# A change to a kernel

A Trainium2 kernel in Tile. Each change is traced through the code before it is run; then its result is given, and at the end why.

## The inputs

From the reference program:

~~~python
D_MODEL = 1024
BATCH = 1
SEQ = 512
DEPTH = 2
CTX_LEN = 256
GRID_W = 64
HEAD_DIM = 64
ATTN_WIDTH = D_MODEL // 2
SGU_WIDTH = D_MODEL // 4
FOURIER_WIDTH = D_MODEL // 4
MIX_WIDTH = ATTN_WIDTH + SGU_WIDTH + FOURIER_WIDTH
N_Q_HEADS = ATTN_WIDTH // HEAD_DIM
N_KV_HEADS = N_Q_HEADS // 4
KV_WIDTH = N_KV_HEADS * HEAD_DIM
SGU_HEAD_DIM = 64
N_SGU_HEADS = SGU_WIDTH // SGU_HEAD_DIM
FOURIER_GROUP_DIM = 64
N_FOURIER_GROUPS = FOURIER_WIDTH // FOURIER_GROUP_DIM
IN_WIDTH = ATTN_WIDTH + 2 * KV_WIDTH + 2 * SGU_WIDTH + FOURIER_WIDTH
Q_END = ATTN_WIDTH
K_END = Q_END + KV_WIDTH
V_END = K_END + KV_WIDTH
U_END = V_END + SGU_WIDTH
G_END = U_END + SGU_WIDTH
WINDOW = 128
BLOCK = 128
CHUNK = 128
D_FF = 4 * D_MODEL
ROPE_THETA = 10000.0
EPS = 1e-6
NEG_INF = -1e30
kernel_name = "hymba_style_hybrid_dit_block"
_drawn_inputs = setup_inputs
def setup_inputs(seed: int = 0) -> dict:
    key = jax.random.key(seed)
    ks = jax.random.split(key, 24)
    f32 = jnp.float32
    nrm = lambda k, shape, s: jax.random.normal(k, shape, f32) * s
    gain = lambda k, shape: 1.0 + 0.05 * jax.random.normal(k, shape, f32)
    return {
        "x": nrm(ks[0], (BATCH, SEQ, D_MODEL), 1.0),
        "c": nrm(ks[1], (BATCH, D_MODEL), 1.0),
        "ctx": nrm(ks[2], (BATCH, CTX_LEN, D_MODEL), 1.0),
        "c_ctx": nrm(ks[3], (D_MODEL,), 1.0),
        "w_ada": nrm(ks[4], (DEPTH, D_MODEL, 6 * D_MODEL), 0.5 * D_MODEL ** -0.5),
        "b_ada": nrm(ks[5], (DEPTH, 6 * D_MODEL), 0.02),
        "g_pre_mix": gain(ks[6], (DEPTH, D_MODEL)),
        "w_in": nrm(ks[7], (DEPTH, D_MODEL, IN_WIDTH), D_MODEL ** -0.5),
        "sink": nrm(ks[8], (DEPTH, N_Q_HEADS), 0.5),
        "w_sgu": nrm(ks[9], (DEPTH, N_SGU_HEADS, CHUNK, CHUNK), 0.5 * CHUNK ** -0.5),
        "b_sgu": gain(ks[10], (DEPTH, N_SGU_HEADS, CHUNK)),
        "g_sgu": gain(ks[11], (DEPTH, N_SGU_HEADS, SGU_HEAD_DIM)),
        "g_mix": gain(ks[12], (DEPTH, MIX_WIDTH)),
        "w_out": nrm(ks[13], (DEPTH, MIX_WIDTH, D_MODEL), MIX_WIDTH ** -0.5),
        "g_post_mix": gain(ks[14], (DEPTH, D_MODEL)),
        "g_pre_ff": gain(ks[15], (DEPTH, D_MODEL)),
        "w_ff1": nrm(ks[16], (DEPTH, D_MODEL, D_FF), D_MODEL ** -0.5),
        "w_ff2": nrm(ks[17], (DEPTH, D_FF, D_MODEL), D_FF ** -0.5),
        "g_post_ff": gain(ks[18], (DEPTH, D_MODEL)),
    }
def setup_inputs(seed=0):
    import zlib
    import numpy as np
    out = dict(_drawn_inputs(seed))
    spreads = {}
    factors = {'g_pre_mix': 2.949,
     'sink': 64.0,
     'b_sgu': 7.243,
     'g_sgu': 29.578,
     'g_mix': 2.936,
     'g_post_mix': 2.69,
     'g_post_ff': 2.784}
    for name, (base, spread) in spreads.items():
        noise = np.random.default_rng([zlib.crc32(name.encode()), seed]).standard_normal(out[name].shape)
        drawn = base * np.exp(spread * noise) if base else spread * noise
        out[name] = __import__('jax').numpy.asarray(drawn.astype(out[name].dtype))
    for name, factor in factors.items():
        out[name] = (out[name] * factor).astype(out[name].dtype)
    return out
~~~

## The kernel

This version passes the check below.

~~~python
import math
from contextlib import ExitStack
from functools import partial
import numpy as np
import concourse.bass as bass
import concourse.tile as tile
from concourse import mybir
from concourse._compat import with_exitstack
F32 = mybir.dt.float32
F32R = mybir.dt.float32r
BF16 = mybir.dt.bfloat16
AF = mybir.ActivationFunctionType
ALU = mybir.AluOpType
AX = mybir.AxisListType.X
P = 128
D = 1024
KD = D // P
SEQ = 512
CTX = 256
DEPTH = 2
D_FF = 4096
NH = 8
NKV = 2
HD = 64
EPS = 1e-6
NW = 8
HIGH = 100000
GELU_C = math.sqrt(2.0 / math.pi)
BLKS_X = [("x", i) for i in range(SEQ // P)]
BLKS_C = [("c", i) for i in range(CTX // P)]
MOD = {"x": 0, "c": 1}
def _bc(ap, n, axis):
    v = ap.unsqueeze(axis)
    shape = list(v.shape)
    shape[axis] = n
    return v.to_broadcast(shape)
@with_exitstack
def kernel_body(ctx: ExitStack, tc: tile.TileContext, a: dict, out: bass.AP):
    nc = tc.nc
    PSUM = bass.MemoryType.PSUM
    const = ctx.enter_context(tc.tile_pool(name="const", bufs=1))
    lay = ctx.enter_context(tc.tile_pool(name="lay", bufs=2))
    sm = ctx.enter_context(tc.tile_pool(name="sm", bufs=4))
    wp = ctx.enter_context(tc.tile_pool(name="wp", bufs=3))
    act = ctx.enter_context(tc.tile_pool(name="act", bufs=20))
    tmp = ctx.enter_context(tc.tile_pool(name="tmp", bufs=4))
    dram = ctx.enter_context(tc.tile_pool(name="dram", bufs=1, space=bass.MemoryType.DRAM))
    pps = ctx.enter_context(tc.tile_pool(name="pps", bufs=1, space=PSUM))
    def slot(shape, dt, name):
        return act.tile(shape, dt, name=name, tag="slot")
    def h1(shape, dt, name):
        return tmp.tile(shape, dt, name=name, tag="h1", bufs=2)
    def h2(shape, dt, name):
        return tmp.tile(shape, dt, name=name, tag="h2", bufs=2)
    def h3(shape, dt, name):
        return tmp.tile(shape, dt, name=name, tag="h3", bufs=2)
    def etile(shape, dt, name):
        return act.tile(shape, dt, name=name, tag="E", bufs=4)
    def ptile(shape, dt, name):
        return act.tile(shape, dt, name=name, tag="PT", bufs=2)
    def bank(tag, bufs):
        return lambda shape, name: pps.tile(shape, F32, name=name, tag=tag, bufs=bufs)
    def cycle(*allocs):
        state = [0]
        def alloc(shape, name):
            state[0] += 1
            return allocs[state[0] % len(allocs)](shape, name)
        return alloc
    S = bank("S", 3)
    F = bank("F", 3)
    T = bank("T", 1)
    V = bank("V", 1)
    TV = cycle(T, V)
    SF = cycle(S, F)
    def small(shape, name):
        return sm.tile(shape, F32, name=name, tag=name.split("_")[0])
    def load_const(name, shape, dt=F32, src=None, eng=None):
        t = const.tile(shape, dt, name=name)
        (eng or nc.sync).dma_start(t, a[name] if src is None else src)
        return t
    ident = load_const("ident", [P, P])
    rows = act.tile([32, D], F32, name="rows", tag="slot")
    rows2 = const.tile([32, P], F32, name="rows2")
    nc.gpsimd.memset(rows, 0.0)
    nc.gpsimd.memset(rows2, 0.0)
    for r0, n, src in (
        (0, 1, a["c"]),
        (1, 1, a["c_ctx"].rearrange("(o d) -> o d", o=1)),
        (2, 2, a["g_pre_mix"]),
        (4, 2, a["g_pre_ff"]),
        (6, 2, a["g_mix"]),
        (8, 12, a["b_ada"].rearrange("l (j d) -> (l j) d", d=D)),
    ):
        nc.sync.dma_start(rows[r0:r0 + n, :], src)
    nc.sync.dma_start(rows2[0:8, :], a["b_sgu"].rearrange("l h p -> (l h) p"))
    nhalf = const.tile([P, 8], F32, name="nhalf")
    nc.vector.memset(nhalf, -0.5)
    phalf = const.tile([P, 8], F32, name="phalf")
    nc.vector.memset(phalf, 0.5)
    ones = const.tile([P, 1], F32, name="ones")
    nc.vector.memset(ones, 1.0)
    cols = const.tile([P, KD, 32], F32, name="cols")
    for hf in range(2):
        ps = F([P, 4, 32], f"rowT{hf}")
        for k in range(4):
            kk = 4 * hf + k
            nc.tensor.transpose(ps[:, k], rows[:, kk * P:(kk + 1) * P], ident[:32, :32])
        nc.vector.tensor_copy(cols[:, 4 * hf:4 * hf + 4], ps)
    bsg = const.tile([P, 32], F32, name="bsg")
    ps = F([P, 32], "rowT2")
    nc.tensor.transpose(ps, rows2, ident[:32, :32])
    nc.vector.tensor_copy(bsg, ps)
    silu = const.tile([P, KD, 32], F32, name="silu")
    nc.vector.memset(silu, 0.0)
    th = const.tile([P, KD, 2], F32, name="th")
    nc.scalar.activation(th, cols[:, :, 0:2], AF.Tanh, scale=0.5)
    nc.vector.tensor_scalar(out=th, in0=th, scalar1=0.5, scalar2=0.5, op0=ALU.mult, op1=ALU.add)
    nc.vector.tensor_tensor(out=silu[:, :, 0:2], in0=th, in1=cols[:, :, 0:2], op=ALU.mult)
    identb = const.tile([P, P], BF16, name="identb")
    nc.vector.tensor_copy(identb, ident)
    mask = const.tile([P, 2, P], BF16, name="mask")
    nc.gpsimd.dma_start(mask, a["mask"])
    sinkb = const.tile([P, DEPTH * NH], F32, name="sinkb")
    nc.sync.dma_start(sinkb, a["sink"].rearrange("l h -> (l h)").rearrange("(o n) -> o n", o=1)
                      .to_broadcast([P, DEPTH * NH]))
    bd = const.tile([P, 2, 2, P], F32R, name="bd")
    nc.gpsimd.dma_start(bd, a["bd"])
    def split(hi, lo, src):
        nc.scalar.copy(hi, src)
        nc.vector.tensor_tensor(out=lo, in0=src, in1=hi.bitcast(F32), op=ALU.subtract)
    def power(o, i, scale, bias, expo):
        n = i.shape[-1]
        nc.gpsimd.tensor_scalar(out=o, in0=i, scalar1=scale, scalar2=bias, op0=ALU.mult, op1=ALU.add)
        e = nhalf[:, 0:n] if expo < 0 else phalf[:, 0:n]
        nc.gpsimd.tensor_tensor(out=o, in0=o, in1=e, op=ALU.pow)
    def sumsq(src, name, scale=1.0 / 32.0):
        ms = small([P, 1], f"ms_{name}")
        junk = h3(list(src.shape), BF16, f"junk_{name}")
        nc.scalar.activation(junk, src, AF.Square, scale=scale, accum_out=ms)
        return ms
    def wunit(src, shape, name, lo_eng=None):
        raw = wp.tile(shape, F32, name=f"raw_{name}", tag="raw", bufs=2)
        nc.sync.dma_start(raw, src)
        hi = wp.tile(shape, F32R, name=f"hi_{name}", tag="w", bufs=NW)
        lo = wp.tile(shape, F32R, name=f"lo_{name}", tag="w", bufs=NW)
        nc.scalar.copy(hi, raw)
        (lo_eng or nc.vector).tensor_tensor(out=lo, in0=raw, in1=hi.bitcast(F32), op=ALU.subtract)
        return hi, lo
    modc = {}
    gates = {}
    COLQ = {0: 0, 1: 1, 3: 2, 4: 3}
    def ada_start(l):
        modc[l] = lay.tile([P, 4, KD, 2], F32, name=f"mod{l}", tag="mod")
    def ada_quad(l, q, alloc, alloct, wtile):
        ps = alloc([P, 256], f"ada{l}{q}")
        for k in range(KD):
            w = wtile([P, 4, 256], F32, f"wa{l}{q}{k}")
            nc.sync.dma_start(w, a["w_ada"][l, k * P:(k + 1) * P, q * D:(q + 1) * D]
                              .rearrange("p (g f) -> p g f", g=4))
            for g in range(4):
                nc.tensor.matmul(ps[32 * g:32 * g + 32, :], silu[:, k, :], w[:, g, :],
                                 start=(k == 0), stop=(k == KD - 1))
            yield
        row = tmp.tile([P, 256], F32, name=f"arow{l}{q}", tag="arow", bufs=1)
        nc.vector.tensor_copy(row, ps)
        if q in COLQ:
            pt = alloct([P, 2, P], f"adaT{l}{q}")
            for t in range(2):
                nc.tensor.transpose(pt[:, t], row[:, t * P:(t + 1) * P], ident)
            dst = modc[l][:, COLQ[q]]
            src = pt.rearrange("p t (g r) -> p t g r", r=32)
            dv = dst.rearrange("p (g t) r -> p t g r", t=2)
            bcol = cols[:, :, 8 + 6 * l + q].rearrange("p (g t) -> p t g", t=2)
            for r in range(2):
                nc.vector.tensor_tensor(out=dv[:, :, :, r], in0=src[:, :, :, r], in1=bcol, op=ALU.add)
            if q in (1, 4):
                gp = cols[:, :, (2 if q == 1 else 4) + l]
                for r in range(2):
                    nc.vector.scalar_tensor_tensor(out=dst[:, :, r], in0=dst[:, :, r], scalar=1.0,
                                                   in1=gp, op0=ALU.add, op1=ALU.mult)
        else:
            gpost = a["g_post_mix" if q == 2 else "g_post_ff"]
            br = h3([P, 2, 256], F32, f"br{l}{q}")
            nc.gpsimd.memset(br, 0.0)
            for r in range(2):
                for g in range(4):
                    p0 = 32 * g + r
                    nc.sync.dma_start(br[p0:p0 + 1, 0, :],
                                      a["b_ada"][l:l + 1, q * D + g * 256:q * D + (g + 1) * 256])
                    nc.sync.dma_start(br[p0:p0 + 1, 1, :], gpost[l:l + 1, g * 256:(g + 1) * 256])
            nc.gpsimd.tensor_tensor(out=row, in0=row, in1=br[:, 0], op=ALU.add)
            nc.gpsimd.tensor_tensor(out=row, in0=row, in1=br[:, 1], op=ALU.mult)
            for r, kind in enumerate("xc"):
                if kind == "c" and l == DEPTH - 1:
                    continue
                gd = dram.tile([1, D], F32, name=f"gate{l}{q}{r}")
                for g in range(4):
                    p0 = 32 * g + r
                    nc.sync.dma_start(gd[:, g * 256:(g + 1) * 256], row[p0:p0 + 1, :])
                gates[l, q, kind] = gd
    def wa(shape, dt, name):
        return wp.tile(shape, dt, name=name, tag="wa", bufs=2)
    def ada_rest(steps, alloc, alloct):
        for l, q in steps:
            yield from ada_quad(l, q, alloc, alloct, wa)
    def load_gate(l, q, kind):
        g = wp.tile([P, D], F32, name=f"G{l}{q}{kind}", tag="gate", bufs=1)
        nc.sync.dma_start(g, gates[l, q, kind].to_broadcast([P, D]))
        return g
    class Feat:
        def __init__(self, kind, name, whole):
            self.kind = kind
            self.whole = whole
            if not whole:
                self.t = [[slot([P, 4, 2, P], F32R, f"{name}{kind}{b}{h}") for h in range(2)]
                          for b in range(4 if kind == "x" else 2)]
            elif kind == "x":
                self.t = [slot([P, 2, SEQ], F32R, f"{name}x{k}") for k in range(KD)]
            else:
                self.t = [slot([P, 2, 2, CTX], F32R, f"{name}c{k}") for k in range(KD // 2)]
        def ap(self, k, hl, t0, n):
            if not self.whole:
                return self.t[t0 // P][k // 4][:, k % 4, hl, :]
            if self.kind == "x":
                return self.t[k][:, hl, t0:t0 + n]
            return self.t[k // 2][:, k % 2, hl, t0:t0 + n]
        def dest(self, k2, b0, i):
            if self.whole:
                k = 2 * k2 + i
                return self.ap(k, 0, b0 * P, 2 * P), self.ap(k, 1, b0 * P, 2 * P), (i, slice(None))
            t = self.t[b0 + i][k2 // 2]
            k = 2 * k2 % 4
            return t[:, k:k + 2, 0], t[:, k:k + 2, 1], (slice(None), slice(i * P, (i + 1) * P))
    def normed(xt, name):
        ms = sumsq(xt, f"pre{name}")
        r = small([P, 1], f"r_pre{name}")
        power(r, ms, 1.0, EPS, -0.5)
        xn = slot([P, D], F32, f"xn{name}")
        nc.vector.tensor_scalar(out=xn, in0=xt, scalar1=r, scalar2=None, op0=ALU.mult)
        return xn
    def modulate(xns, feat, b0, l, which, alloc):
        nm = f"{feat.kind}{b0}{l}{which}"
        A = modc[l][:, 2 * which + 1, :, MOD[feat.kind]]
        S = modc[l][:, 2 * which, :, MOD[feat.kind]]
        n = len(xns) * P
        for k2 in range(KD // 2):
            ps = alloc([P, 2, n], f"xT{nm}{k2}")
            for k in range(2):
                kk = 2 * k2 + k
                for i, xn in enumerate(xns):
                    nc.tensor.transpose(ps[:, k, i * P:(i + 1) * P], xn[:, kk * P:(kk + 1) * P], ident)
            v = h2([P, 2, n], F32, f"xv{nm}{k2}")
            for k in range(2):
                kk = 2 * k2 + k
                nc.scalar.activation(v[:, k], ps[:, k], AF.Identity, bias=S[:, kk:kk + 1], scale=A[:, kk:kk + 1])
            for i in range(2):
                hi, lo, (si, sj) = feat.dest(k2, b0, i)
                nc.gpsimd.tensor_scalar(out=hi, in0=v[:, si, sj], scalar1=1.0, scalar2=1.0,
                                        op0=ALU.mult, op1=ALU.mult)
                nc.vector.tensor_tensor(out=lo, in0=v[:, si, sj], in1=hi.bitcast(F32), op=ALU.subtract)
    later = []
    def flush():
        for f in later:
            f()
        later.clear()
    def in_group(l, nm, c0, c1, feats, consume, alloc, alloc2):
        n = c1 - c0
        kk = D // n
        units = [wunit(a["w_in"][l, u * kk * P:(u + 1) * kk * P, c0:c1].rearrange("(k p) f -> p k f", p=P),
                       [P, kk, n], f"in{l}{nm}{u}", (nc.gpsimd, nc.vector)[u % 2]) for u in range(KD // kk)]
        def project(kind, b):
            ps = alloc([P, n], f"pin{l}{nm}{kind}{b}")
            f = feats[kind]
            i = 0
            for k in range(KD):
                hi, lo = units[k // kk]
                for xh, w in ((0, hi), (0, lo), (1, hi)):
                    nc.tensor.matmul(ps, f.ap(k, xh, b * P, P), w[:, k % kk],
                                     start=(i == 0), stop=(i == 3 * KD - 1))
                    i += 1
            flush()
            consume(kind, b, ps, alloc2)
        return project
    def rotate(ps, rope, nh, which, b, name):
        o = h1([P, nh, HD], F32, f"ro{name}")
        t = h2([P, nh, HD], F32, f"rt{name}")
        v = ps.rearrange("p (h d) -> p h d", d=HD)
        cos = rope[:, 2 * which, b, :]
        sin = rope[:, 2 * which + 1, b, :].rearrange("p (c s f) -> p c s f", c=2, s=2)
        nc.vector.tensor_tensor(out=o, in0=v, in1=_bc(cos, nh, 1), op=ALU.mult)
        v5 = v.rearrange("p h (c s f) -> p h c s f", c=2, s=2)
        t5 = t.rearrange("p h (c s f) -> p h c s f", c=2, s=2)
        for s in range(2):
            nc.vector.tensor_tensor(out=t5[:, :, :, s], in0=v5[:, :, :, 1 - s],
                                    in1=_bc(sin[:, :, s], nh, 1), op=ALU.mult)
        nc.vector.tensor_tensor(out=o, in0=o, in1=t, op=ALU.add)
        return o
    xres = {("x", b): a["x"][0, b * P:(b + 1) * P, :] for b in range(4)}
    xres.update({("c", b): a["ctx"][0, b * P:(b + 1) * P, :] for b in range(2)})
    def load_x(key, name):
        t = wp.tile([P, D], F32, name=name, tag="xl", bufs=2)
        nc.sync.dma_start(t, xres[key])
        return t
    feats0 = {"c": Feat("c", "f00", False), "x": Feat("x", "f00", False)}
    xl0 = {}
    ada_start(0)
    for q in (0, 1):
        for _ in ada_quad(0, q, F, F, slot):
            pass
    for kind, b in (("c", 0), ("x", 0), ("x", 2)):
        xns = [normed(load_x((kind, b + i), f"xl0{kind}{b + i}"), f"0{kind}{b + i}") for i in range(2)]
        modulate(xns, feats0[kind], b, 0, 0, TV)
    def layer(l, feats):
        last = l == DEPTH - 1
        mixk = "x" if last else "cx"
        blocks = [kb for kb in BLKS_C + BLKS_X if kb[0] in mixk]
        gs = lay.tile([P, 256], F32, name=f"gs{l}", tag="gs", bufs=1)
        nc.sync.dma_start(gs, a["g_sgu"][l].rearrange("h d -> (h d)").rearrange("(o n) -> o n", o=1)
                          .to_broadcast([P, 256]))
        wsr = h1([P, 4, P], F32, f"wsr{l}")
        nc.sync.dma_start(wsr, a["w_sgu"][l].rearrange("h p q -> p h q"))
        wsT = lay.tile([P, 2, 4, P], F32R, name=f"wsT{l}", tag="wsT", bufs=1)
        ps = TV([P, 4, P], f"wsps{l}")
        for h in range(4):
            nc.tensor.transpose(ps[:, h], wsr[:, h], ident)
        split(wsT[:, 0], wsT[:, 1], ps)
        KTx = [slot([P, 2, SEQ], F32R, f"KTx{l}{j}") for j in range(NKV)]
        KTc = slot([P, NKV, 2, CTX], F32R, f"KTc{l}")
        Vx = slot([P, 4, NKV, 2, HD], F32R, f"Vx{l}")
        Vc = lay.tile([P, 2, NKV, 2, HD], F32R, name=f"Vc{l}", tag="Vc", bufs=1)
        VV = {"x": Vx, "c": Vc}
        Fm = {}
        def got_kv(kind, b, ps, alloc):
            nm = f"{l}{kind}{b}"
            if kind == "x":
                kr = rotate(ps[:, 0:128], ROPE[0], NKV, 1, b, f"k{nm}")
            else:
                kr = h1([P, NKV, HD], F32, f"kr{nm}")
                nc.vector.tensor_copy(kr, ps[:, 0:128].rearrange("p (h d) -> p h d", d=HD))
            ks = h3([P, NKV, 2, 2, HD], F32R, f"ks{nm}")
            krb = _bc(kr, 2, 2)
            split(ks[:, :, 0], ks[:, :, 1], krb)
            vv = ps[:, 128:256].rearrange("p (h d) -> p h d", d=HD)
            split(VV[kind][:, b, :, 0], VV[kind][:, b, :, 1], vv)
            def rest():
                pk = alloc([P, NKV, 2, P], f"pk{nm}")
                for j in range(NKV):
                    for hl in range(2):
                        nc.tensor.transpose(pk[:, j, hl], ks[:, j, hl].bitcast(F32).rearrange("p a d -> p (a d)"),
                                            ident)
                if kind == "x":
                    for j in range(NKV):
                        nc.scalar.copy(KTx[j][:, :, b * P:(b + 1) * P], pk[:, j])
                else:
                    nc.scalar.copy(KTc[:, :, :, b * P:(b + 1) * P], pk)
            later.append(rest)
        def got_f(kind, b, ps, alloc):
            if b % 2 == 0:
                Fm[kind, b // 2] = slot([P, 2, 2, 256], F32R, f"F{l}{kind}{b // 2}")
            f = Fm[kind, b // 2]
            split(f[:, b % 2, 0], f[:, b % 2, 1], ps)
        QT = {}
        ROPE = []
        def got_q(j, kind, b, ps, alloc):
            nm = f"{l}{kind}{b}{j}"
            if kind == "x":
                qr = rotate(ps, ROPE[0], 4, 0, b, f"q{nm}")
            else:
                qr = h1([P, 4, HD], F32, f"qr{nm}")
                nc.vector.tensor_scalar(out=qr, in0=ps.rearrange("p (h d) -> p h d", d=HD),
                                        scalar1=HD ** -0.5, scalar2=None, op0=ALU.mult)
            qs = h3([P, 4, 2, HD], F32R, f"qs{nm}")
            split(qs[:, :, 0], qs[:, :, 1], qr)
            def rest():
                if j == 0:
                    QT[kind, b] = slot([P, NH, P], F32R, f"QT{nm}")
                pq = alloc([P, 4, P], f"pq{nm}")
                for h in range(4):
                    nc.tensor.transpose(pq[:, h], qs[:, h].bitcast(F32).rearrange("p a d -> p (a d)"), ident)
                nc.scalar.copy(QT[kind, b][:, 4 * j:4 * j + 4], pq)
            later.append(rest)
        Msf = {}
        ugw = {}
        def gelu2(ps, out_, name):
            z2 = h1([P, 256], F32, f"z2{name}")
            nc.scalar.activation(z2, ps, AF.Square)
            nc.vector.tensor_scalar(out=z2, in0=z2, scalar1=0.044715, scalar2=1.0, op0=ALU.mult, op1=ALU.add)
            nc.vector.tensor_tensor(out=z2, in0=z2, in1=ps, op=ALU.mult)
            nc.scalar.activation(z2, z2, AF.Tanh, scale=GELU_C)
            nc.vector.scalar_tensor_tensor(out=out_, in0=z2, scalar=1.0, in1=ps, op0=ALU.add, op1=ALU.mult)
            return z2
        def got_u(kind, b, ps, alloc):
            s2 = tmp.tile([P, 256], F32, name=f"s2{l}{kind}{b}", tag="s2", bufs=4)
            gelu2(ps, s2, f"u{l}{kind}{b}")
            ugw[kind, b] = s2
        def got_g(kind, b, ps, alloc):
            nm = f"{l}{kind}{b}"
            w = h2([P, 256], F32, f"gv{nm}")
            sq = gelu2(ps, w, f"g{nm}").rearrange("p (h d) -> p h d", d=HD)
            w4 = w.rearrange("p (h d) -> p h d", d=HD)
            nc.scalar.activation(sq, w4, AF.Square)
            ss = small([P, 4], f"gss_{nm}")
            nc.vector.reduce_sum(out=ss, in_=sq, axis=AX)
            r4 = small([P, 4], f"gr_{nm}")
            power(r4, ss, 1.0 / HD, 4.0 * EPS, -0.5)
            nc.vector.tensor_tensor(out=w4, in0=w4, in1=_bc(r4, HD, 2), op=ALU.mult)
            nc.vector.tensor_tensor(out=w, in0=w, in1=gs, op=ALU.mult)
            vs = h3([P, 2, 256], F32R, f"vs{nm}")
            split(vs[:, 0], vs[:, 1], w)
            def rest():
                pm = alloc([P, 4, HD], f"pm{nm}")
                for h in range(4):
                    for i, (wh, vh) in enumerate(((0, 0), (0, 1), (1, 0))):
                        nc.tensor.matmul(pm[:, h], wsT[:, wh, h], vs[:, vh, h * HD:(h + 1) * HD],
                                         start=(i == 0), stop=(i == 2))
                s2 = ugw[kind, b]
                nc.vector.tensor_tensor(out=w4, in0=pm, in1=_bc(bsg[:, 4 * l:4 * l + 4], HD, 2), op=ALU.add)
                nc.vector.tensor_tensor(out=s2, in0=s2, in1=w, op=ALU.mult)
                ms = sumsq(s2, f"s{nm}", 1.0 / 16.0)
                rs = small([P, 1], f"rs_{nm}")
                power(rs, ms, 1.0, 4.0 * EPS, -0.5)
                ugw[kind, b] = (s2, rs)
            later.append(rest)
        ra, rf = {}, {}
        def gsplit(m, src, k):
            g = cols[:, k, 6 + l:7 + l]
            nc.scalar.activation(m[:, 0], src, AF.Copy, scale=g)
            nc.vector.scalar_tensor_tensor(out=m[:, 1], in0=src, scalar=g, in1=m[:, 0].bitcast(F32),
                                           op0=ALU.mult, op1=ALU.subtract)
        def finish_s(kind, msf, nb):
            rf_ = small([P, nb], f"rf_{l}{kind}")
            nc.gpsimd.tensor_tensor(out=rf_, in0=msf, in1=nhalf[:, 0:nb], op=ALU.pow)
            q = small([P, nb], f"fq_{l}{kind}")
            nc.gpsimd.tensor_tensor(out=q, in0=msf, in1=phalf[:, 0:nb], op=ALU.pow)
            for b in range(nb):
                rf[kind, b] = rf_[:, b:b + 1]
                s2, rs = ugw[kind, b]
                nc.vector.tensor_scalar(out=s2, in0=s2, scalar1=rs, scalar2=q[:, b:b + 1],
                                        op0=ALU.mult, op1=ALU.mult)
                pt = F([P, 2, P], f"sT{l}{kind}{b}")
                for j in range(2):
                    nc.tensor.transpose(pt[:, j], s2[:, j * P:(j + 1) * P], ident)
                m = Msf[kind, b]
                for j in range(2):
                    gsplit(m[:, j], pt[:, j], 4 + j)
        def fourier(kind):
            n_ = SEQ if kind == "x" else CTX
            nb = n_ // P
            H = n_ // 2
            tabs = []
            src = a["dft_x" if kind == "x" else "dft_c"]
            per = D // n_
            for u in range(nb // per if nb > per else 1):
                n = min(per, nb)
                pr = []
                for hl in range(2):
                    t = wp.tile([P, n, n_], F32R, name=f"dft{l}{kind}{u}{hl}", tag="w", bufs=NW)
                    nc.gpsimd.dma_start(t, src[hl, u * n * P:(u + 1) * n * P, :]
                                        .rearrange("(k p) f -> p k f", p=P))
                    pr.append(t)
                tabs.append(pr)
            gg = []
            for j in range(2):
                ps = F([P, n_], f"f1{l}{kind}{j}")
                i = 0
                for b in range(nb):
                    f = Fm[kind, b // 2]
                    n = min(per, nb)
                    t = tabs[b // n]
                    for fh, th_ in ((0, 0), (0, 1), (1, 0)):
                        nc.tensor.matmul(ps, f[:, b % 2, fh, j * P:(j + 1) * P], t[th_][:, b % n, :],
                                         start=(i == 0), stop=(i == 3 * nb - 1))
                        i += 1
                g = (slot if kind == "x" else h3)([P, 2, n_], F32R, f"g1{l}{kind}{j}")
                split(g[:, 0], g[:, 1], ps)
                gg.append(g)
            yield
            for b in range(nb):
                Msf[kind, b] = slot([P, 4, 2, P], F32R, f"Msf{l}{kind}{b}")
            for j in range(2):
                g = gg[j]
                pp = F([P, H + 2], f"fP{l}{kind}{j}")
                pq = F([P, H], f"fQ{l}{kind}{j}")
                for o, c0, n, cs in ((pp, 0, H + 2, 0), (pq, H, H, 1)):
                    for i, (ch, gh) in enumerate(((0, 0), (0, 1), (1, 0))):
                        nc.tensor.matmul(o, bd[:, cs, ch], g[:, gh, c0:c0 + n], start=(i == 0), stop=(i == 2))
                q = h1([P, H], F32, f"fq{l}{kind}{j}")
                nc.scalar.copy(q, pq)
                y = h2([P, n_], F32, f"fy{l}{kind}{j}")
                nc.vector.tensor_tensor(out=y[:, 1:H], in0=pp[:, 1:H], in1=q[:, 1:H], op=ALU.subtract)
                nc.vector.tensor_tensor(out=y[:, H + 1:n_][:, ::-1], in0=pp[:, 1:H], in1=q[:, 1:H], op=ALU.add)
                nc.vector.tensor_copy(y[:, 0:H + 1:H], pp[:, 0:H + 1:H])
                for b in range(nb):
                    m = Msf[kind, b]
                    gsplit(m[:, 2 + j], y[:, b * P:(b + 1) * P], 6 + j)
                nc.gpsimd.tensor_tensor(out=y, in0=y, in1=y, op=ALU.mult)
                pr = F([P, nb], f"fr{l}{kind}{j}")
                for b in range(nb):
                    nc.tensor.matmul(pr[:, b:b + 1], y[:, b * P:(b + 1) * P], ones, start=True, stop=True)
                if j == 0:
                    ms = small([P, nb], f"fms_{l}{kind}")
                    nc.vector.tensor_scalar(out=ms, in0=pr, scalar1=1.0 / 256, scalar2=EPS,
                                            op0=ALU.mult, op1=ALU.add)
                else:
                    nc.vector.scalar_tensor_tensor(out=ms, in0=pr, scalar=1.0 / 256, in1=ms,
                                                   op0=ALU.mult, op1=ALU.add)
            yield
            finish_s(kind, ms, nb)
            yield
        Ma = {}
        def att_scores(kind, b, j):
            nm = f"{l}{kind}{b}{j}"
            lob = list(range(max(0, b - 1), min(4, b + 2))) if kind == "x" else []
            nl = len(lob) * P
            edge = [(c, c - b) for c in lob if c != b]
            tail = nl + CTX > 512
            nm_, nt = (512, P) if tail else (nl + CTX, 0)
            nst = 3 if tail else 2
            qt = QT[kind, b]
            pieces = {}
            for pr in range(2):
                hs = [4 * j + 2 * pr, 4 * j + 2 * pr + 1]
                n2 = f"{nm}{pr}"
                mx = small([P, 2, nst], f"mx_{n2}")
                nc.gpsimd.tensor_copy(mx[:, :, nst - 1], sinkb[:, l * NH + hs[0]:l * NH + hs[0] + 2])
                if nl:
                    main = [S([P, nm_], f"pl{n2}{i}") for i in range(2)]
                else:
                    both = S([P, 2, nm_], f"pl{n2}")
                    main = [both[:, i] for i in range(2)]
                tl = S([P, 2, P], f"pc{n2}") if tail else None
                for i, h in enumerate(hs):
                    if nl:
                        k0 = lob[0] * P
                        for hl in range(2):
                            nc.tensor.matmul(main[i][:, 0:nl], qt[:, h], KTx[j][:, hl, k0:k0 + nl],
                                             start=(hl == 0), stop=False)
                        for e, (c, d) in enumerate(edge):
                            o = (c - lob[0]) * P
                            nc.tensor.matmul(main[i][:, o:o + P], identb, mask[:, 0 if d < 0 else 1],
                                             start=False, stop=(e == len(edge) - 1))
                    for hl in range(2):
                        nc.tensor.matmul(main[i][:, nl:nm_], qt[:, h], KTc[:, j, hl, 0:nm_ - nl],
                                         start=(hl == 0), stop=(hl == 1))
                    if tail:
                        for hl in range(2):
                            nc.tensor.matmul(tl[:, i], qt[:, h], KTc[:, j, hl, P:CTX],
                                             start=(hl == 0), stop=(hl == 1))
                if nl:
                    for i in range(2):
                        nc.vector.reduce_max(out=mx[:, i, 0:1], in_=main[i], axis=AX)
                else:
                    nc.vector.reduce_max(out=mx[:, :, 0], in_=both, axis=AX)
                if tail:
                    nc.vector.reduce_max(out=mx[:, :, 1], in_=tl, axis=AX)
                neg = small([P, 2], f"nm_{n2}")
                nc.vector.tensor_reduce(out=neg, in_=mx, op=ALU.max, axis=AX, negate=True)
                su = small([P, 2, nst], f"su_{n2}")
                sk = small([P, 2], f"sk_{n2}")
                nc.vector.tensor_tensor(out=sk, in0=mx[:, :, nst - 1], in1=neg, op=ALU.add)
                E = etile([P, 2, 512], F32, f"E{n2}")
                Et = tmp.tile([P, 2, P], F32, name=f"Et{n2}", tag="Et", bufs=4) if tail else None
                for i in range(2):
                    nc.scalar.activation(E[:, i, 0:nm_], main[i], AF.Exp, bias=neg[:, i:i + 1],
                                         accum_out=su[:, i, 0:1])
                    if tail:
                        nc.scalar.activation(Et[:, i], tl[:, i], AF.Exp, bias=neg[:, i:i + 1],
                                             accum_out=su[:, i, 1:2])
                nc.scalar.activation(su[:, :, nst - 1], sk, AF.Exp)
                ri = small([P, 2], f"ri_{n2}")
                nc.vector.reduce_sum(out=ri, in_=su, axis=AX)
                nc.vector.reciprocal(ri, ri)
                for i in range(2):
                    for t, w in ((E, nm_), (Et, nt)):
                        if w:
                            nc.gpsimd.tensor_scalar(out=t[:, i, 0:w], in0=t[:, i, 0:w], scalar1=ri[:, i:i + 1],
                                                    scalar2=1.0, op0=ALU.mult, op1=ALU.mult)
                    h = 2 * pr + i
                    for c in range(nm_ // P):
                        pieces[h, c] = E[:, i, c * P:(c + 1) * P]
                    if tail:
                        pieces[h, nm_ // P] = Et[:, i]
            return lob, pieces
        def att_values(kind, b, j, lob, pieces, rest):
            nm = f"{l}{kind}{b}"
            nch = len(lob) + 2
            at = tmp.tile([P, 2, P], F32, name=f"at{nm}{j}", tag="at", bufs=2)
            po = V([P, 4, P], f"pv{nm}{j}")
            for c in range(nch):
                pt = T([P, 4, P], f"pt{nm}{j}{c}")
                for h in range(4):
                    nc.tensor.transpose(pt[:, h], pieces[h, c], ident)
                if c == 1 and rest:
                    rest()
                ps_ = ptile([P, 2, 4, P], F32R, f"PT{nm}{j}{c}")
                split(ps_[:, 0], ps_[:, 1], pt)
                v = Vx[:, lob[c], j] if c < len(lob) else Vc[:, c - len(lob), j]
                v = v.rearrange("p a d -> p (a d)")
                for hl in range(2):
                    nc.tensor.matmul(po, v, ps_[:, hl], start=(c == 0 and hl == 0),
                                     stop=(c == nch - 1 and hl == 1))
            up = tmp.tile([HD, 2, 2, P], F32, name=f"up{nm}{j}", tag="up", bufs=1)
            nc.scalar.copy(up, po[HD:P].rearrange("p (a e) t -> p a e t", e=2))
            pv = po[0:HD].rearrange("p (a e) t -> p a e t", e=2)
            for e in range(2):
                nc.vector.tensor_tensor(out=at[HD * e:HD * e + HD], in0=pv[:, :, e], in1=up[:, :, e], op=ALU.add)
            if j == 0:
                Ma[kind, b] = act.tile([P, 4, 2, P], F32R, name=f"Ma{nm}", tag="Ma", bufs=4)
            for k in range(2):
                gsplit(Ma[kind, b][:, 2 * j + k], at[:, k], 2 * j + k)
            nc.gpsimd.tensor_tensor(out=at, in0=at, in1=at, op=ALU.mult)
            def rest():
                pr = T([P, 1], f"ar{nm}{j}")
                for k in range(2):
                    nc.tensor.matmul(pr, at[:, k], ones, start=(k == 0), stop=(k == 1))
                if j == 0:
                    ra[kind, b] = small([P, 1], f"ams_{nm}")
                    nc.vector.tensor_scalar(out=ra[kind, b], in0=pr, scalar1=1.0 / 512, scalar2=EPS,
                                            op0=ALU.mult, op1=ALU.add)
                else:
                    r = small([P, 1], f"ra_{nm}")
                    nc.vector.scalar_tensor_tensor(out=r, in0=pr, scalar=1.0 / 512, in1=ra[kind, b],
                                                   op0=ALU.mult, op1=ALU.add)
                    nc.gpsimd.tensor_tensor(out=r, in0=r, in1=nhalf[:, 0:1], op=ALU.pow)
                    ra[kind, b] = r
            return rest
        def postnorm(kind, b, y, G, which, dest):
            nm = f"{l}{kind}{b}{which}"
            xt = load_x((kind, b), f"xr{nm}")
            ms = sumsq(y, f"post{nm}")
            r = small([P, 1], f"rp_{nm}")
            power(r, ms, 1.0, EPS, -0.5)
            nc.vector.scalar_tensor_tensor(out=y, in0=y, scalar=r, in1=G, op0=ALU.mult, op1=ALU.mult)
            nc.vector.tensor_tensor(out=y, in0=y, in1=xt, op=ALU.add)
            if dest is None:
                dest = dram.tile([P, D], F32, name=f"res{nm}")
                xres[kind, b] = dest
            if dest is not False:
                nc.sync.dma_start(dest, y)
            return y
        def out_pair(kind, bs, alloc, feat=None):
            ys = {b: slot([P, D], F32, f"y{l}{kind}{b}") for b in bs}
            for n in range(2):
                cs = slice(n * 512, (n + 1) * 512)
                for part in (1, 0):
                    units = [wunit(a["w_out"][l, u * 256:(u + 1) * 256, cs].rearrange("(k p) f -> p k f", p=P),
                                   [P, 2, 512], f"out{l}{kind}{bs[0]}{n}{u}", nc.gpsimd)
                             for u in (2 * part, 2 * part + 1)]
                    for b in bs:
                        ps = alloc([P, 512], f"po{l}{kind}{b}{n}{part}")
                        i = 0
                        for k in range(4):
                            hi, lo = units[k // 2]
                            m = (Msf if part else Ma)[kind, b]
                            for mh, w in ((0, hi), (0, lo), (1, hi)):
                                nc.tensor.matmul(ps, m[:, k, mh], w[:, k % 2], start=(i == 0), stop=(i == 11))
                                i += 1
                        if part:
                            nc.scalar.activation(ys[b][:, cs], ps, AF.Copy, scale=rf[kind, b])
                        else:
                            nc.vector.scalar_tensor_tensor(out=ys[b][:, cs], in0=ps, scalar=ra[kind, b],
                                                           in1=ys[b][:, cs], op0=ALU.mult, op1=ALU.add)
                    yield
            xns = []
            for b in bs:
                y = postnorm(kind, b, ys[b], G[kind], 0, None)
                if feat is not None:
                    xns.append(normed(y, f"{l}m{kind}{b}"))
            if xns:
                modulate(xns, feat, bs[0], l, 1, TV)
        f2 = {}
        G = {}
        def units(kind, b0, b1):
            return [(kind, b, j) for b in range(b0, b1) for j in range(NKV)]
        def flow(us, fill):
            prev = rest = None
            steps = list(fill)
            for i, u in enumerate(us):
                with tc.high_priority(offset=HIGH):
                    cur = att_scores(*u)
                    if prev:
                        rest = att_values(*prev, rest)
                prev = (*u, *cur)
                for f in steps[i * len(steps) // len(us):(i + 1) * len(steps) // len(us)]:
                    f()
            with tc.high_priority(offset=HIGH):
                att_values(*prev, rest)()
            flush()
        COLS = {"q0": (0, partial(got_q, 0)), "q1": (256, partial(got_q, 1)), "kv": (512, got_kv),
                "u": (768, got_u), "g": (1024, got_g), "f": (1280, got_f)}
        def steps(it, n):
            def one():
                next(it, None)
            def rest():
                for _ in it:
                    pass
            return [one] * (n - 1) + [rest]
        def do(nm, blocks, alloc=F, alloc2=F):
            c0, got = COLS[nm]
            box = []
            def begin():
                box.append(in_group(l, nm + blocks[0][0], c0, c0 + 256, feats, got, alloc, alloc2))
            return [begin] + [lambda kb=kb: box[0](*kb) for kb in blocks]
        def now(fs):
            for f in fs:
                f()
        def load_rope():
            t = wp.tile([P, 4, 4, HD], F32, name=f"rope{l}", tag="xl", bufs=2)
            nc.sync.dma_start(t, a["rope"])
            ROPE.append(t)
        def gate(kind):
            return [flush, lambda: G.update({kind: load_gate(l, 2, kind)})]
        load_rope()
        if not last:
            for nm in ("kv", "q0", "q1"):
                now(do(nm, BLKS_C, SF, TV))
            flush()
            flow(units("c", 0, 2), do("u", BLKS_C) + do("g", BLKS_C) + do("f", BLKS_C) + [flush]
                 + do("kv", BLKS_X) + steps(fourier("c"), 4) + do("q0", BLKS_X) + do("q1", BLKS_X))
            fill = (steps(ada_rest([(0, 2)], F, F), 9) + gate("c") + steps(out_pair("c", [0, 1], F), 5)
                    + do("f", BLKS_X) + do("u", BLKS_X) + do("g", BLKS_X) + [flush]
                    + steps(ada_rest([(0, 3)], F, F), 9) + gate("x") + steps(fourier("x"), 4)
                    + steps(ada_rest([(0, 4)], F, F), 9) + steps(out_pair("x", [0, 1], F), 5))
        else:
            for nm, blocks in (("kv", BLKS_C + BLKS_X), ("q0", BLKS_X), ("q1", BLKS_X)):
                now(do(nm, blocks, SF, TV))
            flush()
            fill = (do("f", BLKS_X) + do("u", BLKS_X) + do("g", BLKS_X) + gate("x") + steps(fourier("x"), 4)
                    + steps(out_pair("x", [0, 1], F), 5))
        flow(units("x", 0, 4), fill)
        late = [("x", 0)]
        if not last:
            late.append(("c", 0))
        for kind, b in late:
            f2[kind] = Feat(kind, f"f{l}1", True)
            xns = [normed(load_x((kind, b + i), f"xm{l}{kind}{b + i}"), f"{l}m{kind}{b + i}") for i in range(2)]
            modulate(xns, f2[kind], b, l, 1, TV)
        for _ in out_pair("x", [2, 3], SF, f2["x"]):
            pass
        NG = D_FF // 256
        kinds = [k for k in "xc" if k in mixk]
        ntok = {"x": SEQ, "c": CTX}
        H = {}
        W2 = {}
        def ff1(g):
            units = [wunit(a["w_ff1"][l, u * 512:(u + 1) * 512, g * 256:(g + 1) * 256]
                           .rearrange("(k p) f -> p k f", p=P), [P, 4, 256], f"f1{l}{g}{u}") for u in range(2)]
            H[g] = {}
            if "c" in kinds:
                t = ptile([P, 2, 2, CTX], F32R, f"hc{l}{g}")
                H[g]["c"] = [t[:, 0], t[:, 1]]
            H[g]["x"] = [etile([P, 2, SEQ], F32R, f"hx{l}{g}{j}") for j in range(2)]
            for kd in kinds[::-1]:
                n = ntok[kd]
                for j in range(2):
                    ps = S([P, n], f"h{l}{g}{j}{kd}")
                    i = 0
                    next(ada, None)
                    for k in range(KD):
                        hi, lo = units[k // 4]
                        for w, xh in ((hi, 0), (hi, 1), (lo, 0)):
                            nc.tensor.matmul(ps, w[:, k % 4, j * P:(j + 1) * P], f2[kd].ap(k, xh, 0, n),
                                             start=(i == 0), stop=(i == 3 * KD - 1))
                            i += 1
                    hv = H[g][kd][j]
                    r = h1([P, n], F32, f"r{l}{g}{j}{kd}")
                    nc.scalar.activation(r, ps, AF.Relu)
                    nc.scalar.activation(hv[:, 0], r, AF.Square)
                    nc.gpsimd.tensor_tensor(out=r, in0=r, in1=r, op=ALU.mult)
                    nc.vector.tensor_tensor(out=hv[:, 1], in0=r, in1=hv[:, 0].bitcast(F32), op=ALU.subtract)
        Y = {}
        def ff2(g):
            units = [wunit(a["w_ff2"][l, g * 256 + c * P:g * 256 + (c + 1) * P, :]
                           .rearrange("(k p) f -> p k f", p=P), [P, 1, D], f"f2{l}{g}{c}") for c in range(2)]
            for kd in kinds[::-1]:
                for b in range(ntok[kd] // P):
                    if g == 0:
                        Y[kd, b] = slot([P, D], F32, f"Y{l}{kd}{b}")
                    for n in range(2):
                        cs = slice(n * 512, (n + 1) * 512)
                        ps = F([P, 512], f"f2{l}{g}{kd}{b}{n}")
                        i = 0
                        for c in range(2):
                            hv = H[g][kd][c]
                            hi, lo = units[c]
                            for hh, w in ((0, hi), (0, lo), (1, hi)):
                                nc.tensor.matmul(ps, hv[:, hh, b * P:(b + 1) * P], w[:, 0, cs],
                                                 start=(i == 0), stop=(i == 5))
                                i += 1
                        if g == 0:
                            nc.scalar.copy(Y[kd, b][:, cs], ps)
                        else:
                            nc.vector.tensor_tensor(out=Y[kd, b][:, cs], in0=Y[kd, b][:, cs], in1=ps, op=ALU.add)
        nxt = {}
        ada = iter(())
        if not last:
            ada_start(l + 1)
            ada = ada_rest([(l, 5)] + [(l + 1, q) for q in range(6)], T, V)
        ff1(0)
        for g in range(NG):
            if g + 1 < NG:
                ff1(g + 1)
            ff2(g)
        for _ in ada:
            pass
        for kd in kinds[::-1]:
            G = load_gate(l, 5, kd)
            if not last:
                nxt[kd] = Feat(kd, f"f{l + 1}0", False)
            for b0 in range(0, ntok[kd] // P, 2):
                xns = []
                for b in (b0, b0 + 1):
                    if last:
                        dest = out[0, b * P:(b + 1) * P, :]
                    else:
                        dest = None if kd == "x" else False
                    y = postnorm(kd, b, Y[kd, b], G, 1, dest)
                    if not last:
                        xns.append(normed(y, f"{l}f{kd}{b}"))
                if xns:
                    modulate(xns, nxt[kd], b0, l + 1, 0, TV)
        return nxt
    feats = feats0
    for l in range(DEPTH):
        feats = layer(l, feats)
def _round12(v):
    m, e = np.frexp(v)
    return np.ldexp(np.rint(m * 4096.0) / 4096.0, e)
def _parts(v):
    hi = _round12(v)
    return np.stack([hi, v - hi]).astype(np.float32)
def _dft(n):
    t = np.arange(n)[:, None]
    kc = np.arange(n // 2 + 1)[None, :]
    ks = np.arange(1, n // 2)[None, :]
    w = 2.0 * np.pi / n
    tab = np.concatenate([np.cos(w * ((t * kc) % n)), np.sin(w * ((t * ks) % n))], axis=1) / math.sqrt(n)
    return _parts(tab)
def _constants():
    i = np.arange(P)
    mask = np.zeros((P, 2, P), np.float32)
    mask[:, 0] = np.where(i[None, :] >= i[:, None], 0.0, -1e30)
    mask[:, 1] = np.where(i[None, :] <= i[:, None], 0.0, -1e30)
    k = np.arange(HD)
    w = 2.0 * np.pi / HD
    ang = w * ((k[:, None] * k[None, :]) % HD)
    bd = np.zeros((P, 2, 2, P), np.float32)
    for cs, f in enumerate((np.cos, np.sin)):
        m = _parts(f(ang) / math.sqrt(HD))
        for g in range(2):
            for hl in range(2):
                bd[g * HD:(g + 1) * HD, cs, hl, g * HD:(g + 1) * HD] = m[hl]
    f32 = np.float32
    pos = np.arange(SEQ)
    row = (pos // 64).astype(f32)
    col = (pos % 64).astype(f32)
    nf = HD // 4
    inv = (f32(10000.0) ** (-np.arange(nf, dtype=f32) / f32(nf))).astype(f32)
    ar, ac = row[:, None] * inv, col[:, None] * inv
    cos = np.concatenate([np.cos(ar), np.cos(ar), np.cos(ac), np.cos(ac)], axis=1).astype(f32)
    sin = np.concatenate([-np.sin(ar), np.sin(ar), -np.sin(ac), np.sin(ac)], axis=1).astype(f32)
    s = f32(HD ** -0.5)
    rope = np.stack([cos * s, sin * s, cos, sin])
    rope = rope.reshape(4, 4, P, HD).transpose(2, 0, 1, 3)
    return {
        "ident": np.eye(P, dtype=f32),
        "mask": mask,
        "rope": np.ascontiguousarray(rope),
        "bd": bd,
        "dft_x": _dft(SEQ),
        "dft_c": _dft(CTX),
    }
_INS = ["x", "c", "ctx", "c_ctx", "w_ada", "b_ada", "g_pre_mix", "w_in", "sink", "w_sgu", "b_sgu", "g_sgu",
        "g_mix", "w_out", "g_post_mix", "g_pre_ff", "w_ff1", "w_ff2", "g_post_ff"]
def build(nc, arrays):
    args = {}
    for name, v in arrays.items():
        args[name] = nc.dram_tensor(f"in_{name}", v.shape, mybir.dt.from_np(v.dtype), kind="ExternalInput").ap()
    out = nc.dram_tensor("out_0", (1, SEQ, D), F32, kind="ExternalOutput").ap()
    with tile.TileContext(nc, schedule_with_timeline_sim=True) as tc:
        kernel_body(tc, args, out)
def kernel(**inputs):
    import concourse.bacc as bacc
    from concourse.bass_utils import run_bass_kernel_spmd
    nc = bacc.Bacc("TRN2", target_bir_lowering=False, num_devices=1, dynamic_dma_scratch_size=3072)
    arrays = {name: np.ascontiguousarray(inputs[name]) for name in _INS}
    arrays.update(_constants())
    build(nc, arrays)
    r = run_bass_kernel_spmd(nc, [{f"in_{k}": v for k, v in arrays.items()}], core_ids=[0])
    return r.results[0]["out_0"]
~~~

## The check

Each version is built for the chip and then run in the instruction-level simulator with its race detector on. The run must end, and the outputs must be finite and agree with the reference within bounds. A version can fail by a data race, a semaphore race, a deadlock, NaN or inf, wrong values, a read of memory that it has not written, or a refusal by the build. The simulator fills memory that was never written with NaN and refuses most reads of bytes that still belong to an earlier tile. Tile gives a tile its slot at its first write; tiles of one tag take their slots in the order in which the code first writes them, while other ready work may be reordered; a deadlock over slots is found when the kernel is built. The race detector takes semaphore waits and drains, with what follows from them, as order. Queue order serves between TensorE's matmuls and transposes, except in the row-tile case below; on another engine it does not order a compute instruction's write after an earlier compute instruction's read, whatever the distance. It also counts as data races, when nothing orders them, two engines on one PSUM bank and 32-partition quadrant, reads included; two matmuls from different row tiles of one tiling mode into one bank and quadrant; and two Pool instructions in which different Q7 cores both read or both write the same 16 partitions, the cores being counted from each operand's start partition. A wait on an engine's compute instruction covers its earlier compute instructions. Most reads of SBUF or PSUM bytes last written under another tensor's name are refused, padding included.

## Change 1, to the kernel above

~~~diff
--- before.py
+++ after.py
@@ -640,9 +640,9 @@
             return y
         def out_pair(kind, bs, alloc, feat=None):
             ys = {b: slot([P, D], F32, f"y{l}{kind}{b}") for b in bs}
-            for n in range(2):
-                cs = slice(n * 512, (n + 1) * 512)
-                for part in (1, 0):
+            for part in (1, 0):
+                for n in range(2):
+                    cs = slice(n * 512, (n + 1) * 512)
                     units = [wunit(a["w_out"][l, u * 256:(u + 1) * 256, cs].rearrange("(k p) f -> p k f", p=P),
                                    [P, 2, 512], f"out{l}{kind}{bs[0]}{n}{u}", nc.gpsimd)
                              for u in (2 * part, 2 * part + 1)]
@@ -667,7 +667,7 @@
                 if feat is not None:
                     xns.append(normed(y, f"{l}m{kind}{b}"))
             if xns:
-                modulate(xns, feat, bs[0], l, 1, TV)
+                modulate(xns, feat[kind], bs[0], l, 1, F)
         f2 = {}
         G = {}
         def units(kind, b0, b1):
@@ -695,6 +695,18 @@
                 for _ in it:
                     pass
             return [one] * (n - 1) + [rest]
+        def weave(main, *sides):
+            r = []
+            for i, m in enumerate(main):
+                r.append(m)
+                for sd in sides:
+                    r += sd[i * len(sd) // len(main):(i + 1) * len(sd) // len(main)]
+            return r
+        def prenorm2(kind, b):
+            if kind not in f2:
+                f2[kind] = Feat(kind, f"f{l}1", True)
+            xns = [normed(load_x((kind, b + i), f"xm{l}{kind}{b + i}"), f"{l}m{kind}{b + i}") for i in range(2)]
+            modulate(xns, f2[kind], b, l, 1, F)
         def do(nm, blocks, alloc=F, alloc2=F):
             c0, got = COLS[nm]
             box = []
@@ -716,26 +728,27 @@
                 now(do(nm, BLKS_C, SF, TV))
             flush()
             flow(units("c", 0, 2), do("u", BLKS_C) + do("g", BLKS_C) + do("f", BLKS_C) + [flush]
-                 + do("kv", BLKS_X) + steps(fourier("c"), 4) + do("q0", BLKS_X) + do("q1", BLKS_X))
-            fill = (steps(ada_rest([(0, 2)], F, F), 9) + gate("c") + steps(out_pair("c", [0, 1], F), 5)
-                    + do("f", BLKS_X) + do("u", BLKS_X) + do("g", BLKS_X) + [flush]
-                    + steps(ada_rest([(0, 3)], F, F), 9) + gate("x") + steps(fourier("x"), 4)
-                    + steps(ada_rest([(0, 4)], F, F), 9) + steps(out_pair("x", [0, 1], F), 5))
+                 + weave(do("kv", BLKS_X) + do("q0", BLKS_X) + do("q1", BLKS_X),
+                         steps(fourier("c"), 4), steps(ada_rest([(0, 2)], F, F), 9)))
+            fill = (gate("c") + steps(out_pair("c", [0, 1], F), 5)
+                    + weave(do("f", BLKS_X) + do("u", BLKS_X) + do("g", BLKS_X) + [flush],
+                            steps(ada_rest([(0, 3), (0, 4)], F, F), 17))
+                    + gate("x") + steps(fourier("x"), 4) + steps(out_pair("x", [0, 1], F), 5))
         else:
             for nm, blocks in (("kv", BLKS_C + BLKS_X), ("q0", BLKS_X), ("q1", BLKS_X)):
                 now(do(nm, blocks, SF, TV))
             flush()
             fill = (do("f", BLKS_X) + do("u", BLKS_X) + do("g", BLKS_X) + gate("x") + steps(fourier("x"), 4)
                     + steps(out_pair("x", [0, 1], F), 5))
+        o23 = out_pair("x", [2, 3], F, f2)
+        fill += steps(o23, 3)[:2]
+        if not last:
+            fill.append(lambda: prenorm2("c", 0))
         flow(units("x", 0, 4), fill)
-        late = [("x", 0)]
-        if not last:
-            late.append(("c", 0))
-        for kind, b in late:
-            f2[kind] = Feat(kind, f"f{l}1", True)
-            xns = [normed(load_x((kind, b + i), f"xm{l}{kind}{b + i}"), f"{l}m{kind}{b + i}") for i in range(2)]
-            modulate(xns, f2[kind], b, l, 1, TV)
-        for _ in out_pair("x", [2, 3], SF, f2["x"]):
+        next(o23)
+        next(o23)
+        prenorm2("x", 0)
+        for _ in o23:
             pass
         NG = D_FF // 256
         kinds = [k for k in "xc" if k in mixk]
~~~

### Trace

1. The diff, hunk by hunk.
- Hunk 1: `out_pair` swaps loops to `part` outer, `n` inner; touches `ys` (tag `slot`), `w`/`raw` tags, reads of `Msf`, `Ma`, `rf`, `ra`.
- Hunk 2: `modulate` takes `feat[kind]` and PSUM tag `F` (3 banks) instead of `TV`.
- Hunk 3: new `weave` and `prenorm2` (tags `xl`, `slot`, `F`, `h2`, `h3`, `ms`, `r`; reads `xres`, `modc`).
- Hunk 4: ada (0,2) woven into the c flow with `kv/q0/q1` and `fourier("c")`; ada (0,3),(0,4) woven with `f/u/g`; all on `F`.
- The rest of hunk 4: two steps of `o23` and `prenorm2("c", 0)` join the x fill; `late` removed; `o23` on `F`, not `SF`.

2. Hunk 1. The order is now (1,0),(1,1),(0,0),(0,1). Part 1 writes `ys[b][:, cs]` by `AF.Copy`, part 0 adds to it; each half is written before it is read. Does a part-0 step run before `ra` is final? `ra[kind, b]` becomes final in `rest` of unit j=1, run inside the next `att_values` at `c == 1`.
- Layer 0 fill: 2+5+33+2+4+5+2+1 = 54 entries over 8 units; bounds 0,6,13,20,27,33,40,47,54. `out_pair("x",[0,1])` sits at 46..50; part 0 at 48,49, trip 7. The rest of (x,1,1) ran in trip 5.
- Layer 1 fill: 15+2+4+5+2 = 28; bounds 0,3,7,10,14,17,21,24,28. `out_pair` at 21..25, part 0 at 23 (trip 6) and 24. Final by then.
- c pair at 2..6: `ra["c", *]` was finished at the end of the c flow by `att_values(*prev, rest)()`.
All reads see the final value.

3. `o23`. `steps(o23, 3)[:2]` is two `next` calls: both part 1, needing only `Msf` and `rf` of x2, x3, set by `finish_s` at fill 44 (layer 0) or 19 (layer 1). The two `next(o23)` after the flow are part 0, with `Ma`/`ra` of x3 complete. The final loop runs `postnorm` with `G["x"]` and `feat["x"]`, created by `prenorm2("x", 0)` just before. `prenorm2("c", 0)` reads `xres["c", *]`, redirected at fill 6, and `modc[0]` columns 2,3, finished at the end of the weave. `G["x"]` (tag `gate`, one buffer) is loaded after c postnorms. Names and values hold.

4. The c-flow weave: main 15 entries, sides 4 and 9. Fourier slices `i*4//15`: steps after main 3, 7, 11, 14. Ada slices `i*9//15`: after main 1,3,4,6,8,9,11,13,14. `gate("c")` follows the last, so `gates[0,2,"c"]` exists. `ada_quad` holds `ps = alloc([P, 256])` from main 1 to main 14: one of three `F` banks, leaving two.

5. Do two banks suffice? Fourier stage 2 after main 7, j=0: `pp`, `pq` take both; readers on ACT/DVE free them; `pr` follows after `y`, which already depends on them. j=1 alike. `in_group.project`: `ps`, then `flush()` allocates `pk`/`pq` while `ps` is still unread (`consume` follows): ada + ps + pq = 3. It fits exactly; the earlier `ps` readers are traced before. In the second weave, ada (0,3) holds `ps` then `pt` at its end (`row` copy frees `ps`); `got_g` rest `pm` with `ps` makes 3. Tile assigns a slot from the free pool at first write, so the long-lived tile does not block a rotation. `F` closes.

6. Small tags between a deferred `rest` and interleaved work. `got_q` writes `qs` in `h3` (2 buffers), read by `rest` at the next `flush`. Fourier c stage 1 after main 3 (kv x2): `g = h3(...)` twice for kind c. At that point `ks` of x2 (`h3`) is pending in `later`. So `h3` holds: `ks` x2 (read at flush in main 4), `g1c0`, `g1c1`. Three tiles, two slots. `g1c1`'s first write waits for a release: `ks` x2 is released by its transposes, traced later (main 4) but depending only on `ks` and an `F` bank `pk`. `g1c0` is last read in stage 2 after main 7.

7. Can `pk` x2 be had while `g1c1` waits? `F` first-write order: ada `ps` (main 1), `pin kv x2`, `f1c0`, `f1c1`, `pin kv x3`, `pk` x2. Between, ada steps only accumulate. `f1c1` stays held until `split(g[:, 0], g[:, 1], ps)` runs, which needs the `h3` slot. Banks: ada (held until main 14), `f1c1` (blocked), `pin kv x3` in the third. `pin kv x3` is freed only when its readers finish: `rotate`, and the split into `Vx`; `ks` x3 is split from `kr` (SBUF), `krb = _bc(kr, 2, 2)`, not from `ps`. `rotate` needs `h1` and `h2` slots. `h1`: `kr` x2 freed after its split, `ro` x3 gets a slot. `h2`: `rt` frees at once. So `pin kv x3` releases without `h3`, `pk` x2 gets the bank, `ks` x2 releases, `g1c1` is written. That first cycle opens.

8. Next in `h3` order: `ks` x3 (main 4). Both slots now hold `g1c0`, `g1c1`, last read by the stage-2 matmuls into `pp`/`pq`, traced after main 7. In the passing order all four Fourier steps ran back to back after kv, so no `h3` tile lay between. Now `ks` x3, then `qs` x0 (main 6), `qs` x1 (main 7) precede stage 2. `ks` x3 waits until `g1c0` is released, which needs `fP c0` and `fQ c0` written.

9. `F` order before `fP c0`: `pin q0 x0` (main 6), then its `flush()` allocates `pk` x3, whose first write is `nc.tensor.transpose(pk[:, j, hl], ks[:, j, hl]...)` reading `ks` x3. Fill positions: 10 entries precede the weave, 38 in all over 4 units, bounds 0,9,19,28,38; main 4 is entry 17, main 5 entry 19, stage 2 entry 23. The trip at 19 runs attention on `S`,`T`,`V` with no `flush` (its `rest` is the attention one). So `pk` x3 is traced on `F` before `fP c0`. Tiles of one tag are first written in code order: `fP c0` waits on `pk` x3, `pk` x3 waits on `ks` x3, `ks` x3 waits on an `h3` slot, both slots wait on `fP`/`fQ` matmuls. A cycle, independent of schedule. Other `h3` users (such as `junk` in `sumsq`) come later in order or are already released, and free neither slot here.

10. Remaining places, briefly. Tag `slot` (20): `ys` x2,x3 and the c `Feat` (4 tiles) are now first written inside the x flow, which raises pressure and could form a second cycle later. Tag `w` (8): DFT tables and units interleave with released readers. `modulate` on `F` allocates [P,2,256] fp32, 2 KiB, one bank; operands are unchanged in legality.

11. Weighing. Values and names close (steps 2–3). The `h3`/`F` cycle of steps 8–9 is in layer 0's c flow, is certain from trace order, and a slot deadlock is found at build, ahead of any run-time fault. The forecast is a deadlock.

Verdict before the run: it deadlocks (chance of passing: 5 in 100).

### Result

The version deadlocked.

~~~text
DeadlockException: Deadlock detected!
Tile gs1_9318 (needed by I-9319, InstDMACopy from kernel.py::318) is waiting for a slot of tag 'gs' of pool 'lay' (bufs=1); all of that tag's slots are held by gs0_459.
Tile xr0c10_2397 (needed by I-2398, InstDMACopy from kernel.py::302) is waiting for a slot of tag 'xl' of pool 'wp' (bufs=2); all of that tag's slots are held by rope0_476, xr0c00_2385.
Tile mx_0x100_2495 (needed by I-2496, InstTensorCopy from kernel.py::525) is waiting for a slot of tag 'mx' of pool 'sm' (bufs=4); all of that tag's slots are held by mx_0x000_2049, mx_0x001_2079, mx_0x010_2273, mx_0x011_2303.
Tile ks0x3_1348 (needed by I-1349, InstTensorCopy from kernel.py::129) is waiting for a slot of tag 'h3' of pool 'tmp' (bufs=2); all of that tag's slots are held by g10c0_1291, g10c1_1301.
Tile raw_out0c012_2153 (needed by I-2154, InstDMACopy from kernel.py::143) is waiting for a slot of tag 'raw' of pool 'wp' (bufs=2); all of that tag's slots are held by raw_out0c002_2113, raw_out0c003_2119.
Tile hi_out0c002_2115 (needed by I-2117, InstTensorCopy from kernel.py::146) is waiting for a slot of tag 'w' of pool 'wp' (bufs=8); all of that tag's slots are held by hi_in0q0x0_1441, hi_in0q0x1_1447, hi_in0q1x0_1766, hi_in0q1x1_1772, lo_in0q0x0_1442, lo_in0q0x1_1448, lo_in0q1x0_1767, lo_in0q1x1_1773.
Tile wa032_2489 (needed by I-2490, InstDMACopy from kernel.py::158) is waiting for a slot of tag 'wa' of pool 'wp' (bufs=2); all of that tag's slots are held by wa030_2422, wa031_2456.
If the tiles on a line above must be live at the same time, raise bufs= for their tag or give some of them another tag.
  line 901, in kernel: build(nc, arrays)
  line 893, in build: with tile.TileContext(nc, schedule_with_timeline_sim=True) as tc:
~~~

## Trying a fix

Steps 8 and 9 found it: ks0x3_1348 waits for an h3 slot held by g10c0_1291 and g10c1_1301. A repair must put `pk` of x3 and both Fourier stages before the next h3 tile. Moving g1 to the tight tag slot would cost two more of its 20.

~~~diff
--- before.py
+++ after.py
@@ -729,6 +729,6 @@
             flush()
             flow(units("c", 0, 2), do("u", BLKS_C) + do("g", BLKS_C) + do("f", BLKS_C) + [flush]
-                 + weave(do("kv", BLKS_X) + do("q0", BLKS_X) + do("q1", BLKS_X),
-                         steps(fourier("c"), 4), steps(ada_rest([(0, 2)], F, F), 9)))
+                 + weave(do("kv", BLKS_X) + [flush] + steps(fourier("c"), 4) + do("q0", BLKS_X) + do("q1", BLKS_X),
+                         steps(ada_rest([(0, 2)], F, F), 9)))
             fill = (gate("c") + steps(out_pair("c", [0, 1], F), 5)
                     + weave(do("f", BLKS_X) + do("u", BLKS_X) + do("g", BLKS_X) + [flush],
~~~

The added `flush` lets ks of x3 go before `g1` is written, so both h3 slots are free for it, and no h3 tile falls between the stages. With ada on one F bank, `fP` and `fQ` take exactly the other two. Tag slot reaches 20 of 20 at QT of x3, as in the passing order. The risk left is a hidden second wait in the x flow, where ada, `pin` and `pm` also fill F; the counts close. Chance of passing: 85 in 100.

The patched version passed the check.

The run confirms that the cycle is gone and that the patched version has no other deadlock; it was not run on a chip. The patch cures the fault for the check. It gives up the interleaving of `fourier("c")` with the projections, while ada stays woven. The added `flush` was not tested alone. "A repair must put" is too strong: storage outside `h3` for `g1` would break the cycle too, and one `slot` tile could hold both `g1` tiles. The count of 20 at `QT` of x3 is too high: in code order the last readers of both c `QT` tiles come before it, which leaves eight `Feat` tiles, four for K and V, two `Msf` and four `QT`, 18 in all.

## Why change 1 failed

The deciding rule comes from the check: tiles of one tag are first written in code order. That a tile keeps its slot until its last reader closes the loop. Before the change the four Fourier steps ran back to back, with no other `h3` tile between the stages, and no ada tile held an `F` bank beside them. The other tags listed are likely stalled behind this cycle.

On a chip. The build stops while the instructions are being ordered, so no program exists and nothing reaches a chip.

The trace in hindsight. Steps 8 and 9 decided it, by the real cause, and the positions in step 9 hold. Step 7's list of `F` tiles is incomplete, since `pin` kv x1 and `pk` x0 (main 2) and `pk` x1 (main 3) also come before `f1c0`, but this changes nothing in its conclusion. Step 5's "`F` closes" is false: the number of banks suffices, but the order of first writes on `F` is part of the cycle. Step 10's doubt about `slot` and `w` is settled for this check by the patched version's pass, which adds no `slot` tile and keeps the DFT tables between the `kv` and `q0` units. No step rested on left-out lines.

To carry over. When the steps of a generator are interleaved with other work, list the tiles it holds across each `yield`. Where those tiles hold all of a tag's slots, an interleaved tile of the same tag must wait for the readers of one of them. Then check that those readers do not wait on it in turn, as they did here through the order of first writes on `F`.
